# A change to a kernel

A Trainium2 kernel in raw Bass. Each change is traced through the code before it is run; then its result is given, and at the end why.

## The inputs

From the reference program:

~~~python
D_MODEL = 1024
BATCH = 1
SEQ = 512
DEPTH = 1
MIX_WIDTH = D_MODEL
GMLP_WIDTH = MIX_WIDTH // 2
RWKV_WIDTH = MIX_WIDTH - GMLP_WIDTH
HEAD_DIM = 64
GMLP_HEADS = GMLP_WIDTH // HEAD_DIM
RWKV_HEADS = RWKV_WIDTH // HEAD_DIM
CHUNK = 128
DECAY_LORA = 32
ICLR_LORA = 32
GATE_LORA = 96
RWKV_PROJ = 3 * RWKV_WIDTH + DECAY_LORA + ICLR_LORA + GATE_LORA
IN_WIDTH = 2 * GMLP_WIDTH + RWKV_PROJ
N_GROUPS = 4
EXPERTS_PER_GROUP = 8
N_EXPERTS = N_GROUPS * EXPERTS_PER_GROUP
TOP_K = 2
EXPERT_HIDDEN = 512
MOE_BLOCK = 128
RMS_EPS = 1e-6
LN_EPS = 1e-5
GN_EPS = 64e-5
DEPTH_2 = 2
PLE_DIM = 256
N_EVEN = (DEPTH_2 + 1) // 2
N_ODD = DEPTH_2 // 2
SSD_HEADS = 16
SSD_HEAD_DIM = 64
SSD_INNER = SSD_HEADS * SSD_HEAD_DIM
SSD_GROUPS = 2
SSD_HPG = SSD_HEADS // SSD_GROUPS
SSD_STATE = 128
SSD_CONV = 4
SSD_CHUNK = 128
SSD_XBC = SSD_INNER + 2 * SSD_GROUPS * SSD_STATE
SC_DIM = 1024
SC_CONV = 3
MIX_IN = SSD_INNER + SSD_XBC + SSD_HEADS + 3 * SC_DIM
MIX_OUT = SSD_INNER + SC_DIM
def setup_inputs(seed=0):
    out = dict(first_inputs(seed))
    for name, value in second_inputs(seed + 1).items():
        if name != "x":
            out[name + "_2"] = value
    return out
def setup_inputs(seed=0):
    import zlib
    import numpy as np
    out = dict(_drawn_inputs(seed))
    spreads = {}
    factors = {'ada_b': 4.974,
     'norm1_g': 3.462,
     'gmlp_ln_w': 7.621,
     'gmlp_ln_b': 29.05,
     'gmlp_bs': 3.46,
     'rwkv_w2': 6.962,
     'rwkv_a0': 2.727,
     'rwkv_k_k': 26.138,
     'rwkv_k_a': 5.449,
     'rwkv_gn_w': 27.071,
     'rwkv_gn_b': 46.335,
     'norm2_g': 3.524,
     'router_group_b': 8.0,
     'router_expert_b': 22.628,
     'ssd_conv_b_2': 8.0,
     'ssd_d_2': 4.399,
     'ssd_norm_w_2': 29.595,
     'b_qkv_2': 8.0,
     'attn_sinks_2': 8.0,
     'b_o_2': 5.052,
     'b_ple_gate_2': 8.0}
    for name, (base, spread) in spreads.items():
        noise = np.random.default_rng([zlib.crc32(name.encode()), seed]).standard_normal(out[name].shape)
        drawn = base * np.exp(spread * noise) if base else spread * noise
        out[name] = jnp.asarray(drawn.astype(out[name].dtype))
    for name, factor in factors.items():
        out[name] = (out[name] * factor).astype(out[name].dtype)
    return out
~~~

## The kernel

This version passes the check below. Parts that the changes do not touch are left out, as marked.

~~~python
from contextlib import ExitStack
import numpy as np
import concourse.bass as bass
from concourse import mybir
ALU = mybir.AluOpType
ACT = mybir.ActivationFunctionType
AX = mybir.AxisListType
F32 = mybir.dt.float32
I32 = mybir.dt.int32
F32R = mybir.dt.float32r
P = 128
SEQ = 512
D = 1024
KT = D // P
NCH = SEQ // P
HD = 64
LEVELS = 7
RAW = 4
RING = 8
UNIT = 2048
N_EXP = 32
# ... lines 22 to 32 stand in the diff
HS = FT // 2 + 1
GATE_TILES = (range(HS), range(HS, FT))
HALF_UNITS = (((0, 6), (6, 5)), ((11, 6), (17, 5)))
# ... lines 36 to 116 left out
def dense_plan():
    plan = []
    def unit(group, nk, nc, fill):
# ... lines 120 to 186 left out
FAST_NO = {u: i for i, u in enumerate(FAST)}
# ... lines 188 to 191 left out
def raw_plan():
    slot, use, before = ([None] * len(PLAN) for _ in range(3))
    last, uses = [None] * RAW, [0] * RAW
    for i, u in enumerate(LOAD_ORDER):
        g = PLAN[u][0]
        if u < FIRST_FFN:
            at = i % RAW
        else:
            first_down = g[0] == "down" and g[2:] == (1, 0)
            ways = 2 if g[0] == "gu" or (g[0] == "down" and g[2] == 0) or first_down else\
                3 if g[0] in ("down", "ple_w") else 4
            at = min(range(ways), key=lambda i: last[i])
        uses[at] += 1
        slot[u], use[u], before[u], last[at] = at, uses[at], last[at], u
    return slot, use, before
RAW_SLOT, RAW_USE, RAW_BEFORE = raw_plan()
BLOCK_KINDS = [("gu", 0), ("gu", 1), ("gu", 2), ("gu", 3), ("d", 0), ("d", 1)]
ROUND = (("gu", 0), ("gu", 2), ("d", 0), ("gu", 1), ("d", 1), ("gu", 3))
BLOCK_ORDER = [(kind, j, p - (kind == "d")) for p in range(PAIRS + 1) for kind, j in ROUND
               if 0 <= p - (kind == "d") < PAIRS]
# ... lines 212 to 218 stand in the diff
          for q in ([(*g, h) for h in range({"zv": 2, "ple_w": 4}[g[0]])] if g[0] in ("zv", "ple_w") else [g])]
GROUP_NO = {g: i for i, g in enumerate(GROUPS)}
LAST_GROUP = ("ple_g", 1, 3)
MIX_ORDER = (0, 3, 1, 2)
def aux_plan():
# ... lines 224 to 228 left out
    def two(name, d, lv):
# ... lines 230 to 254 left out
AUX_NO = {name: i for i, name in enumerate(AUX)}
# ... lines 256 to 277 left out
        self.eng, self.sem, self.n = eng, sem, 0
# ... lines 279 to 284 left out
def build(nc, x_t, params, w_dense, p_t, w_moe, out_t, stop=None):
    ctx = ExitStack()
    with ctx:
        at_byte = [SBUF_AT]
        def sb(name, cols_):
            at = at_byte[0]
            at_byte[0] += -(-cols_ * 4 // 32) * 32
            return nc.alloc_sbuf_tensor_at(name, [P, cols_], F32, offset=at)
        sem = Named(nc, ctx)
# ... lines 294 to 305 left out
        psD = ctx.enter_context(nc.psum_tensor("psD", [P, 2, 2, 512], F32))
        psA = ctx.enter_context(nc.psum_tensor("psA", [P, 4, 512], F32))
# ... lines 308 to 315 left out
        def flat(lo, n):
            return arena[:, lo:lo + n]
        def area(lo, tiles):
            return arena[:, lo:lo + tiles * SEQ].rearrange("p (k t) -> p k t", k=tiles)
        X, H, SQA, YC = area(0, 8), area(4096, 8), area(8192, 8), area(22528, 8)
# ... lines 321 to 371 left out
        def area_r(lo, tiles):
            if (lo, tiles) not in rounded:
                rounded[lo, tiles] = nc.alloc_sbuf_tensor_at(f"rounded{lo}_{tiles}", [P, tiles * SEQ], F32R,
                                                             offset=arena_at + 4 * lo)
# ... lines 376 to 426 left out
        def two_banks(name):
            at = AUX_NO[name] % 4
            assert at % 2 == 0
            return psA[:, at:at + 2, :]
        def diagonal(t, b):
            return t[32 * b:32 * b + 32].rearrange("p (j o t) -> p o j t", j=4, o=2)[:, :, :, 32 * b:32 * b + 32]
        def inverse_of(c, b):
# ... lines 434 to 450 stand in the diff
        at = [0]
        def take_small(n, *shape):
            lo = at[0]
            at[0] += n
            v = msmall[:, lo:lo + n]
            if len(shape) == 2:
                return v.rearrange("p (a b) -> p a b", a=shape[0])
            if len(shape) == 3:
                return v.rearrange("p (a b c) -> p a b c", a=shape[0], b=shape[1])
            return v
        LG, GD, GE, GV, OHG = (take_small(n, 4, n // 4) for n in (144, 16, 16, 16, 16))
        GM, GP, GS, M1, M2, E2, W1, W2, T4 = (take_small(4, 4, 1) for _ in range(9))
        SEL, D1, V8, OH1, SEL2, OH2 = (take_small(32, 4, 8) for _ in range(6))
# ... lines 464 to 473 stand in the diff
        IDT, IDV = take_small(BLOCKS + 1), take_small(BLOCKS + 1)
        BOH = take_small(8 * BLOCKS, 8, BLOCKS)
        SOH = flat(MB + 8704, 1024).rearrange("p (n t) -> p n t", n=8)
# ... lines 477 to 483 stand in the diff
        def x_tiles(b, i):
            n = KT * (P, P // 2)[i]
            return flat(16896 + 2304 * b + KT * P * i, n).rearrange("p (k t) -> p k t", k=KT)
        def h_tiles(i):
            return flat(22528 + 512 * i, (512, 256)[i]).rearrange("p (k t) -> p k t", k=4)
        def block_tile(kind, j):
            n = BLOCK_KINDS.index((kind, j))
            t = ring[:, 2 * UNIT * n:2 * UNIT * (n + 1)] if n < 4 else flat(24576 + 2 * UNIT * (n - 4), 2 * UNIT)
            return t.rearrange("p (e n) -> p e n", e=2)
# ... lines 493 to 499 left out
        gate_bank, up_bank, y_banks = psD[:, 0, 0, :], psD[:, 0, 1, :], psD[:, 1, :, :]
        x_banks, h_bank = psA[:, 0:2, :], psA[:, 2, :]
        side_bank, y_side = psA[:, 2, :], psA[:, 3, :]
        XO, SG, HO = flat(16896, 1024), HB[0], flat(22528, 512)
        FILL_BANK = {"x": psD[:, 1, :, :], "xs": psA[:, 3, :], "h": psA[:, 0, :], "hs": psA[:, 1, :]}
        def filled_in(eng, name):
            eng.wait_ge(sem("t_filled"), FILL_NO[name] + 1)
        def fill_taken(eng, name):
# ... lines 508 to 513 stand in the diff
                return FILL_BANK[what].rearrange("p b (k t) -> p (b k) t", k=4)
            if what == "h":
                return FILL_BANK[what].rearrange("p (k t) -> p k t", k=4)
            return FILL_BANK[what][:, 0:(KT if what == "xs" else 4) * 64].rearrange("p (k t) -> p k t", t=64)
        def fill_target(name):
            what, p = name
            if what[0] == "x":
                return x_tiles(p % 2, what == "xs")
            return h_tiles(what == "hs")
        def bc(ap, shape, axis):
            return ap.unsqueeze(axis).to_broadcast(shape)
        def expert_unit(e, j, tile):
            return tile, w_moe[e, j].rearrange("e p n -> p (e n)")
        def over_tile(j):
# ... lines 528 to 544 stand in the diff
            for i in range(N_FIRST, N_FIRST + 2):
                load_dense(i)
            sp_.wait_ge(sem("over_ready"), 1)
            n_over = sp_.value_load(over_i[0:1, MAX_OVER:MAX_OVER + 1], min_val=0, max_val=MAX_OVER)
            with sp_.If(n_over > 0):
                sp_.wait_ge(sem("m_used"), len(BLOCK_ORDER))
                for b in range(MAX_OVER):
                    ex = sp_.value_load(over_i[0:1, b:b + 1], min_val=0, max_val=N_EXP - 1)
                    for j in range(6):
                        if j == 4:
                            sp_.wait_ge(sem("o_gu"), b + 1)
                        dst, src = expert_unit(bass.ds(ex, 1), j, over_tile(j))
                        sp_.dma_start(dst, src).then_inc(sem("o_weights"), 16)
# ... lines 558 to 572 left out
        def scatter_side(pool, p):
            return pool.indirect_dma_start(side_rows, bass.IndirectOffsetOnAxis(ap=side_i[:, p:p + 1], axis=0),
                                           YS[1], None, bounds_check=4 * SEQ - 1, oob_is_err=False)
        def scatter(pool, e, buf):
            return pool.indirect_dma_start(pair_rows, bass.IndirectOffsetOnAxis(ap=pair_i[:, e:e + 1], axis=0),
                                           buf, None, bounds_check=2 * SEQ - 1, oob_is_err=False)
# ... lines 579 to 585 left out
        PRE2 = flat(MB + 22528, 512)
        def moe_pool(pool, step):
            partial_sum(pool, step, [SQA[:, k, :] for k in range(6)], PRE2, "sq2", 0)
# ... lines 589 to 596 stand in the diff
            step(pool.iota(DESC, [[-1, 8]], base=8, channel_multiplier=0, allow_small_or_imprecise_dtypes=True))
# ... lines 598 to 627 stand in the diff
                    pool.nop().then_inc(sem("diag"), 1)
                if p > 0:
                    scatter_pair(p - 1)
            n_over = pool.value_load(over_i[0:1, MAX_OVER:MAX_OVER + 1], min_val=0, max_val=MAX_OVER)
            with pool.If(n_over > 0):
                for b in range(MAX_OVER):
                    gather(pool, OVER + b, XG[0]).then_inc(sem("o_x"), 16)
                    pool.wait_ge(sem("o_ys"), b + 1)
                    scatter(pool, OVER + b, YS[0]).then_inc(sem("o_stored"), 16)
                    pool.wait_ge(sem("o_stored"), (b + 1) * 16)
        def moe_act(act, step, root, ahead, x_hi):
            for k in range(KT):
                act.wait_ge(sem("x_mixed"), k + 1)
                act.activation(SQA[:, k, :], X[:, k, :], ACT.Square).then_inc(sem("sq2"), 1)
# ... lines 642 to 656 left out
                    act.wait_ge(freed(n_), AUX_NO[n_] // 4 + 1)
                act.dma_start(token_rows[P * m:P * m + P, :], HT[:, m, :]).then_inc(sem("rows_out"), 16)
            def take_rows(name):
# ... lines 660 to 666 stand in the diff
                act.activation(HB[1][64:128], side_bank[0:64], ACT.Silu).then_inc(sem("silu_done"), 1)
            def y_copy(p):
                block_done(act, ("d", 1, p))
# ... lines 670 to 672 left out
                    act.wait_ge(sem("over_ready"), 1)
                act.activation(YS[0].rearrange("p (h n) -> p h n", h=2), y_banks, ACT.Copy).then_inc(sem("y_copied"), 1)
# ... lines 675 to 681 stand in the diff
                if p > 0:
# ... lines 683 to 696 stand in the diff
                    act.wait_ge(sem("o_xt"), b + 1)
                    act.activation(XO, x_banks, ACT.Copy).then_inc(sem("o_xe"), 1)
# ... lines 699 to 701 left out
                    act.activation(YS[0], y_banks, ACT.Copy).then_inc(sem("o_ys"), 1)
# ... lines 703 to 719 left out
        def moe_vector(dve, step, take, inv_sqrt, ahead, x_lo, by_token):
# ... lines 721 to 739 left out
            dve.nop().then_inc(sem("routed"), 1)
# ... lines 741 to 753 left out
            le = LG[:, :, 4:36].rearrange("p m (g e) -> p m e g", g=4)
# ... lines 755 to 759 left out
            dve.tensor_tensor(E2, M2, M1, ALU.subtract).then_inc(sem("logit_diff"), 1)
            for oh, full in ((OH1, OHA), (OH2, OHB)):
                step(dve.tensor_tensor(full, bc(OHG, [P, 4, 4, 8], 3), bc(oh, [P, 4, 4, 8], 2), ALU.mult))
            f32v = "p m g e -> p m (g e)"
            A32, B32 = OHA.rearrange(f32v), OHB.rearrange(f32v)
            step(dve.tensor_tensor(OHS, A32, B32, ALU.add))
            dve.nop().then_inc(sem("routed"), 1)
            rk = ("rank",)
            ready(dve, rk)
            inside, total = (bank(rk)[:, lo:lo + 128].rearrange("p (m e) -> p m e", m=4) for lo in (0, 128))
            for m in range(1, 4):
# ... lines 771 to 795 stand in the diff
            step(dve.tensor_tensor(BOH, bc(IOTA[:, 0:BLOCKS], [P, 8, BLOCKS], 1), bc(BLK, [P, 8, BLOCKS], 2),
                                   ALU.is_equal))
            step(dve.tensor_tensor(BOH, BOH, bc(PAIR, [P, 8, BLOCKS], 2), ALU.mult))
            for h in range(2):
# ... lines 800 to 805 stand in the diff
            step(dve.tensor_scalar(T4, E2, 1.0, None, ALU.add))
            step(dve.reciprocal(T4, T4))
            step(dve.tensor_tensor(W1, GP, T4, ALU.mult))
            step(dve.tensor_tensor(W2, W1, E2, ALU.mult))
            ix = ("idx",)
            ready(dve, ix)
            idt, idv = IDT[:, 0:BLOCKS], IDV[:, 0:BLOCKS]
            take(ix, dve.tensor_scalar(idv, bank(ix)[:, 0:BLOCKS], NONE, None, ALU.add))
            step(dve.tensor_scalar(idt, idv, float(SEQ), -float(SEQ), ALU.is_ge, ALU.mult))
# ... lines 815 to 841 stand in the diff
                if p > 0:
                    dve.wait_ge(sem("y_stored1"), 16 * p)
                dve.tensor_copy(YS[1], y_side).then_inc(sem("y_side_copied"), 1)
            def take_side_rows(name):
                filled_in(dve, name)
                dve.tensor_copy(fill_target(name), fill_source(name)).then_inc(sem(f"{name[0]}_taken"), 1)
# ... lines 848 to 864 stand in the diff
            n_over = dve.value_load(over_i[0:1, MAX_OVER:MAX_OVER + 1], min_val=0, max_val=MAX_OVER)
            with dve.If(n_over > 0):
                with dve.Fori(0, MAX_OVER) as b:
# ... lines 868 to 897 left out
        def moe_tensor(pe, aux, filled, dense, colsum, product, keep_clock, spread):
# ... lines 899 to 912 left out
            pe.wait_ge(sem("routed"), 1)
# ... lines 914 to 923 left out
            pe.wait_ge(sem("routed"), 2)
# ... lines 925 to 929 left out
            for n in range(8):
                pe.wait_ge(sem("routed"), n // 4 + 3)
# ... lines 932 to 938 left out
            def gate_up(tiles):
                for i, t in enumerate(tiles):
                    w = t.rearrange("p (k n) -> p k n", k=2)
                    for k in range(2):
                        kk_ = 2 * i + k
# ... lines 944 to 947 left out
            def down(tiles):
                for i, t in enumerate(tiles):
                    w = t.rearrange("p (k n) -> p k n", k=2)
                    for h in range(2):
                        for k in range(2):
                            kk_ = 2 * i + k
# ... lines 954 to 960 left out
            for n in range(4):
                pe.wait_ge(sem(f"aux_free{n}"), (AUX_NO[("idx",)] - n) // 4 + 1)
# ... lines 963 to 965 left out
            def fill(name):
                what, p = name
                if what[0] == "x":
                    pe.wait_ge(sem(f"xg_in{int(what == 'xs')}"), 16 * (p + 1))
                    src = XG[what == "xs"]
                    if p > 2:
                        pe.wait_ge(sem("y_copied" if what == "x" else "y_side_copied"), p - 2)
                    if p > 0:
                        fill_taken(pe, (what, p - 1))
                else:
                    pe.wait_ge(sem("h_done"), 2 * p + 1 + (what == "hs"))
                    src = HB[what == "hs"]
                    if p > 0:
                        fill_taken(pe, (what, p - 1))
                for k in range(KT if what[0] == "x" else 4):
                    rows_ = src[0:P if what in ("x", "h") else 64, P * k:P * k + P]
                    if what == "x":
                        mm = pe.transpose(FILL_BANK[what][:, k // 4, P * (k % 4):P * (k % 4) + P], rows_, ident)
                    elif what == "h":
                        mm = pe.transpose(FILL_BANK[what][:, P * k:P * k + P], rows_, ident)
                    else:
                        mm = pe.transpose(FILL_BANK[what][:, 64 * k:64 * k + 64], rows_, ident[0:64, 0:64])
                mm.then_inc(sem("t_filled"), 1)
            def four_groups(bank_, rows, weights, start, stop_):
                for g in range(4):
                    mm = pe.matmul(bank_[32 * g:32 * g + 32], rows(g), weights(g), start=start, stop=stop_)
                return mm
            def gate_up_block(j, p):
                pe.wait_ge(sem(f"m_in_gu{j}"), 16 * (p + 1))
                w = block_tile("gu", j).rearrange("p e (k n) -> p e k n", k=2)
                main, side = x_tiles(p % 2, 0), x_tiles(p % 2, 1)
# ... lines 997 to 1023 stand in the diff
                w = block_tile("d", i).rearrange("p e (k n) -> p e k n", k=2)
# ... lines 1025 to 1045 stand in the diff
            fill(("xs", 0))
# ... lines 1047 to 1053 stand in the diff
                    down_block(0, p - 1)
                gate_up_block(1, p)
                if p > 0:
# ... lines 1057 to 1067 stand in the diff
                with pe.Fori(0, MAX_OVER) as b:
                    pe.wait_ge(sem("o_x"), (b + 1) * 16)
                    x_rows(None, 0, "o_xt")
# ... lines 1071 to 1205 left out
        def second_pool(pool, step):
# ... lines 1207 to 1231 left out
            step(pool.affine_select(out=BAND[:, P:2 * P], in_=BAND[:, P:2 * P], compare_op=ALU.is_ge, fill=NEG,
                                    base=0, pattern=[[-1, P]], channel_multiplier=1))
# ... lines 1234 to 1238 left out
        def second_act(act, step, root, ahead, x_hi):
# ... lines 1240 to 1331 left out
            def layer_norm(n, root_done=lambda: None, part_done=lambda k: None):
                for k in range(KT):
                    act.wait_ge(sem("ln_c"), KT * n + k + 1)
                    act.activation(SQ2K[:, k, :], X[:, k, :], ACT.Square).then_inc(sem("ln_sq"), 1)
# ... lines 1336 to 1339 left out
                def add_bias(k):
                    part_ready(act, (("gu", "ple")[n % 2], layer), k)
                    act.activation(X[:, k, :], X[:, k, :], ACT.Identity, bias=bias[k]).then_inc(sem("ln_x"), 1)
# ... lines 1343 to 1350 left out
            for layer in range(2):
# ... lines 1352 to 1424 left out
                def plain_silu(j):
                    group_ready(act, ("gu", layer, j))
                    act.activation(SGT[j], dbank(("gu", layer, j))[:, 0, :], ACT.Silu).then_inc(sem("ffn_silu"), 1)
# ... lines 1428 to 1503 left out
        def second_vector(dve, step, take, inv_sqrt, ahead, x_lo, by_token):
# ... lines 1505 to 1537 left out
            def softplus_end(x, s_, s2, q_):
# ... lines 1539 to 1548 left out
                last = acs.rearrange("h (c t) -> h c t", c=4)[:, :, P - 1]
# ... lines 1550 to 1614 left out
            for c in (1, 2):
                for g in range(2):
                    n_ = ("stt", c, g)
                    hs_ = slice(512 * g, 512 * g + 512)
                    if c == 1:
                        first = ("stt", 0, g)
                        dve.wait_ge(freed(first), AUX_NO[first] // 4 + 1)
# ... lines 1622 to 1682 left out
            def layer_norm(n):
# ... lines 1684 to 1698 left out
                for k in range(KT + 1):
# ... lines 1700 to 1702 left out
                    if k >= 1:
                        part_hi_ready(dve, (("gu", "ple")[n % 2], layer), k - 1)
                        dve.scalar_tensor_tensor(X_P[1][:, k - 1, :], X[:, k - 1, :],
                                                 pc(f"ln_{which}_b", 8 * layer + k - 1), X_P[0][:, k - 1, :],
                                                 ALU.add, ALU.subtract).then_inc(sem("x_lo"), 1)
# ... lines 1708 to 1729 left out
            for layer in range(2):
# ... lines 1731 to 1738 left out
                def input_sums():
# ... lines 1740 to 1742 left out
                    dve.tensor_tensor(t1, xq[0][0], xq[0][1], ALU.subtract).then_inc(sem("x_sums"), 1)
                    dve.wait_ge(sem("x_sums"), 4 * layer + 1)
                    dve.scalar_tensor_tensor(t2, t1, -1.0, xq[1][1], ALU.mult, ALU.subtract).then_inc(sem("x_sums"), 1)
                    dve.tensor_tensor(t3, xq[1][1], xq[0][1], ALU.subtract).then_inc(sem("x_sums"), 1)
                    dve.wait_ge(sem("x_sums"), 4 * layer + 2)
                    dve.scalar_tensor_tensor(t4, t2, -1.0, xq[1][0], ALU.mult, ALU.subtract).then_inc(sem("x_sums"), 1)
# ... lines 1749 to 1756 left out
                def pair_lo(s, which):
                    dve.wait_ge(sem("pair_hi"), 2 * s + which + 1)
                    hi, lo_ = (G13, G24)[which][layer]
                    dve.tensor_tensor(lo_, (S13, S24)[which], hi, ALU.subtract).then_inc(sem("pair_lo"), 1)
# ... lines 1761 to 1785 left out
                def hidden_lo(s):
# ... lines 1787 to 1789 left out
                    dve.tensor_tensor(lo_, CB[s % 2][:, 0:2, :], hi, ALU.subtract).then_inc(sem("x_lo"), 1)
# ... lines 1791 to 1913 left out
        def second_tensor(pe, aux, filled, dense, colsum, weights, product, tile_of, spread_stat, keep_clock):
# ... lines 1915 to 2038 left out
            def seven_products(s, run):
                layer, (ab, dc) = layer_of(s), fast_banks(s)
                def fast(bank_, w, i, x, start):
                    for k in range(4):
                        ws = [v[:, QUARTER * i + P * k:QUARTER * i + P * k + P] for v in w]
                        xs = [v(k) for v in x]
# ... lines 2045 to 2088 left out
            for layer in range(2):
# ... lines 2090 to 2158 left out
                for half, run in enumerate(halves_of(layer)):
# ... lines 2160 to 2163 left out
                    for j in range(4):
# ... lines 2165 to 2167 left out
                        dense(("down", layer, half, j),
                              lambda k: (HID_P[0][:, k % HS, :], HID_P[1][:, k % HS, :]),
                              at=("hid", layer) if j == 0 else None, order=lambda k, half=half: FT // 2 * half + k)
# ... lines 2171 to 2175 left out
        def finish(sp_):
            ends = (2, 4, 6, 7, 8) if stop is None else (8,)
            for i, end in enumerate(ends):
                at = slice(SEQ * ends[i - 1] if i else 0, SEQ * end)
                sp_.wait_ge(sem("result"), i + 1)
                sp_.dma_start(out_t[:, at], XF[:, at]).then_inc(sem("stored"), 16)
            sp_.wait_ge(sem("stored"), 16 * len(ends))
        @block.sync
        def _(sp_):
# ... lines 2185 to 2204 left out
            for i in LOAD_ORDER[:N_FIRST]:
# ... lines 2206 to 2211 left out
                if i == last_unit(("zu", 1)) + RAW:
                    for n, h in ((1, 0), (0, 1)):
                        at = g1_at if n == 0 else g2_at
                        sp_.wait_ge(sem("units_done"), last_unit(("zu", h)) + 1)
                        sp_.dma_start(ring[:, at:at + UNIT], w_dense[len(PLAN) + n]).then_inc(sem(f"gm{n + 1}_in"), 16)
# ... lines 2217 to 2226 left out
        def _(pool):
# ... lines 2228 to 2239 left out
            step(pool.affine_select(out=strict_u, in_=strict_u, compare_op=ALU.is_gt, fill=0.0,
                                    base=0, pattern=[[1, P]], channel_multiplier=-1))
            step(pool.affine_select(out=pair[:, 1, :], in_=pair[:, 1, :], compare_op=ALU.is_ge, fill=0.0,
                                    base=0, pattern=[[1, P]], channel_multiplier=-1))
# ... lines 2244 to 2272 left out
            pool.affine_select(out=ws, in_=ws, compare_op=ALU.is_ge, fill=0.0, base=0,
                               pattern=[[0, 8], [1, P]], channel_multiplier=-1).then_inc(sem("ws_causal"), 1)
# ... lines 2275 to 2296 left out
        def _(act):
# ... lines 2298 to 2303 left out
            def cut(n):
# ... lines 2305 to 2309 left out
                src = raw_quarters(FAST_NO[u], 1, 3) if u in FAST_NO else ring_of(u, nk, nco)
                act.activation(parts_of(u, nk, nco)[0], src, ACT.Copy).then_inc(sem("w_hi"), 1)
            ahead = Ahead(cut)
            ahead.limit = last_unit(("zu", 1))
            def x_hi(dst, src, **kw):
                act.activation(dst, src, ACT.Identity if kw else ACT.Copy, **kw).then_inc(sem("x_hi"), 1)
# ... lines 2316 to 2411 left out
            def chain_copy(name, c, dst, src):
                chain_ready(act, name, c)
                act.activation(dst, src, ACT.Copy).then_inc(sem("chain_free"), 1)
# ... lines 2415 to 2469 left out
        def _(dve):
# ... lines 2471 to 2492 left out
            def cut(n):
# ... lines 2494 to 2497 left out
                src = raw_quarters(FAST_NO[u], 1, 3) if u in FAST_NO else ring_of(u, nk, nco)
                dve.tensor_tensor(lo_, src, hi, ALU.subtract).then_inc(sem("w_lo"), 1)
            ahead = Ahead(cut)
            ahead.limit = last_unit(("zu", 1))
            def x_lo(name, k, both, src):
                part_hi_ready(dve, name, k)
                dve.tensor_tensor(both[1][:, k, :], src, both[0][:, k, :], ALU.subtract).then_inc(sem("x_lo"), 1)
# ... lines 2505 to 2538 left out
            def halves(name, h, buf, first):
                ahead.enter((name, h))
                for b in range(2):
# ... lines 2542 to 2544 left out
                    dve.scalar_tensor_tensor(buf[:, j, 1:SEQ], dbank((name, h))[:, b, 0:SEQ - 1], pc("mu_r", n),
                                             buf[:, j, 1:SEQ], ALU.mult, ALU.add).then_inc(sem("shift_b"), 1)
# ... lines 2547 to 2782 left out
            def yc_lo(k, dst, src, hi):
                part_hi_ready(dve, "yc", k)
                dve.tensor_tensor(dst, src, hi, ALU.subtract).then_inc(sem("x_lo"), 1)
# ... lines 2786 to 2812 left out
            for h in range(4):
                ahead.enter(("w_out", h))
                group_ready(dve, ("w_out", h))
                for b in range(2):
                    j = 2 * h + b
                    dve.scalar_tensor_tensor(X[:, j, :], dbank(("w_out", h))[:, b, :], mod[:, 16 + j:17 + j],
                                             X[:, j, :], ALU.mult, ALU.add).then_inc(sem("x_mixed"), 1)
# ... lines 2820 to 2829 left out
        def _(pe):
# ... lines 2831 to 2898 left out
            def modulation(c, j, unit):
# ... lines 2900 to 2903 left out
                at = PCOL["c"][0]
# ... lines 2905 to 2909 left out
            def to_column(name, row, n, last):
                out = aux(name)
                pe.wait_ge(freed(last), AUX_NO[last] // 4 + 1)
# ... lines 2913 to 3028 left out
            def hs(t, h):
# ... lines 3030 to 3238 left out
    for i, (_, nk, nco, fill) in enumerate(PLAN):
# ... lines 3240 to 3255 left out
~~~

## The check

Each version is built for the chip and then run in the instruction-level simulator with its race detector on. The run must end, and the outputs must be finite and agree with the reference within bounds. A version can fail by a data race, a semaphore race, a deadlock, NaN or inf, wrong values, a read of memory that it has not written, or a refusal by the build. The simulator fills memory that was never written with NaN and refuses most reads of bytes that still belong to an earlier tile.

## Change 1, to the kernel above

~~~diff
--- before.py
+++ after.py
@@ -22,11 +22,12 @@
 N_GRP = 4
 EPG = N_EXP // N_GRP
 HID = 512
-CAP = 96
-MAX_OVER = (2 * SEQ - 1) // CAP
-SPLIT = -(-SEQ // CAP)
 PAIRS = N_EXP // 2
 LOW_ROWS = 64
+SIDE_ROWS = 32
+SIDE_SLOTS = 4
+MAX_OVER = 2 * SEQ // (LOW_ROWS + 1)
+OVER_STEPS = -(-(SEQ - LOW_ROWS) // P)
 SBUF_AT = 16512
 FF = 2816
 FT = FF // P
@@ -212,7 +213,8 @@
 BLOCK_NO = {b: i for i, b in enumerate(BLOCK_ORDER)}
 FILL_ORDER = [("x", 0), ("xs", 0)]
 for _p in range(PAIRS + 1):
-    FILL_ORDER += [(_w, _p + 1) for _w in ("x", "xs") if _p + 1 < PAIRS] + [(_w, _p - 1) for _w in ("h", "hs") if _p > 0]
+    FILL_ORDER += [(_w, _p + 1) for _w in ("x", "xs") if _p + 1 < (PAIRS if _w == "x" else SIDE_SLOTS)]
+    FILL_ORDER += [(_w, _p - 1) for _w in ("h", "hs") if 0 <= _p - 1 < (PAIRS if _w == "h" else SIDE_SLOTS)]
 FILL_NO = {name: i for i, name in enumerate(FILL_ORDER)}
 GROUPS = [q for g in dict.fromkeys(p[0] for p in PLAN)
           if g[0] != "ada" and not (g[0] == "gu" and g[2] >= PLAIN_GU)
@@ -434,17 +436,18 @@
             return INV_T[32 * b:32 * b + 32].rearrange("p (o c j i) -> p o c j i", o=2, c=NCH, j=4)[:, :, c]
         FILLED_XI = [(32, 64, 0, 32), (96, P, 64, 96)]
         FILLED_XT = [(0, 32, 32, 64), (64, 96, 96, P), (0, 64, 64, P)]
-        SIDE, OVER = PAIRS, 2 * PAIRS
+        SIDE, OVER = PAIRS, PAIRS + SIDE_SLOTS
         BLOCKS = OVER + MAX_OVER
         X0_P = parts(14336, 27648, 8)
         token_rows = nc.dram_tensor("token_rows", (SEQ, D), F32, kind="Internal").ap()
         pair_rows = nc.dram_tensor("pair_rows", (2 * SEQ, D), F32, kind="Internal").ap()
-        ints = nc.alloc_sbuf_tensor_at("ints", [P, 136], I32, offset=at_byte[0])
+        ints = nc.alloc_sbuf_tensor_at("ints", [P, 112], I32, offset=at_byte[0])
         idx = ints[:, 0:BLOCKS]
-        over_i = ints[:, 44:56]
-        pair_i = ints[:, 56:56 + BLOCKS]
-        side_i = ints[:, 100:100 + PAIRS]
-        side_in = ints[:, 116:116 + PAIRS]
+        over_i = ints[:, 36:37 + MAX_OVER]
+        pair_i = ints[:, 52:52 + BLOCKS]
+        side_i = ints[:, 88:88 + SIDE_SLOTS]
+        side_in = ints[:, 92:92 + SIDE_SLOTS]
+        order_i = ints[:, 96:96 + PAIRS]
         MB = 8192
         HT = flat(MB, 4096).rearrange("p (m d) -> p m d", m=4)
         msmall = flat(MB + 4096, 2560)
@@ -464,10 +467,11 @@
         TMP = take_small(128, 4, 8, 4)
         OHAB = take_small(256, 2, 128)
         OHA, OHB = (OHAB[:, i, :].rearrange("p (m g e) -> p m g e", m=4, g=4) for i in range(2))
+        over_at = at[0]
         OHS, RK, QQ, TA, BASE = (take_small(128, 4, 32) for _ in range(5))
         TB = take_small(256, 2, 128)
         CNT, OVB, INC, BAS, ONE = (take_small(32) for _ in range(5))
-        ROW, BLK, EO = take_small(8), take_small(8), take_small(12)
+        ROW, BLK, EO = take_small(8), take_small(8), take_small(MAX_OVER + 1)
         DESC = take_small(8)
         EID, PAIR = take_small(32), take_small(8)
         IOTA = take_small(P)
@@ -477,7 +481,11 @@
         LGT = flat(MB + 22528, 512)
         NONE = float(4 * SEQ)
         HIGH = TMP.rearrange("p m e g -> p m (e g)")
-        HALF_E, ROW0, SIDE_V = flat(32768, 32), flat(32800, 32), flat(32832, PAIRS)
+        SLOT_E, ROW0, SIDE_V = flat(32768, 32), flat(32800, 32), flat(32832, SIDE_SLOTS)
+        KEY, KEY0, RANK, ORDER = (flat(32836 + PAIRS * i, PAIRS) for i in range(4))
+        MORE, LEFT = take_small(32), take_small(32)
+        PAIR_2 = TB.rearrange("p c n -> p (c n)").rearrange("p (a b) -> p a b", a=PAIRS)
+        OVER_LE = msmall[:, over_at:over_at + 32 * MAX_OVER].rearrange("p (b e) -> p b e", e=32)
         XG = [flat(MB + 6656 + 1024 * i, 1024) for i in range(2)]
         HB = [flat(21504 + 512 * i, 512) for i in range(2)]
         YS = [flat(12800, 1024), flat(13824, 512)]
@@ -508,6 +516,10 @@
             eng.wait_ge(sem(f"{name[0]}_taken"), name[1] + 1)
         def block_done(eng, b):
             eng.wait_ge(sem("m_used"), BLOCK_NO[b] + 1)
+        def main_count(p):
+            return p + 1 + min(p, SIDE_SLOTS)
+        def side_count(p):
+            return 2 * p + 2
         def fill_source(name):
             what, p = name
             if what == "x":
@@ -528,17 +540,24 @@
             return flat(24576 + UNIT * (j % 4), UNIT)
         def moe_sync(sp_, load_dense):
             sp_.wait_ge(sem("units_done"), N_FIRST)
+            pair_weights = w_moe.rearrange("(q e) u p n -> q e u p n", e=2)
+            pair_at = {}
             def load(kind, j, p):
-                src = w_moe[2 * p:2 * p + 2, j + 4 * (kind == "d")].rearrange("e p n -> p e n")
-                sp_.dma_start(block_tile(kind, j), src).then_inc(sem(f"m_in_{kind}{j}"), 16)
+                unit = pair_weights[0:1, :, j + 4 * (kind == "d")] if p == 0 else\
+                    pair_weights[bass.ds(pair_at[p], 1), :, j + 4 * (kind == "d")]
+                sp_.dma_start(block_tile(kind, j), unit.rearrange("q e p n -> p (q e) n"))\
+                   .then_inc(sem(f"m_in_{kind}{j}"), 16)
             for j in (0, 2, 1, 3):
                 load("gu", j, 0)
             sp_.wait_ge(sem("rows_out"), 16 * 4)
             for j in range(2):
                 load("d", j, 0)
+            sp_.wait_ge(sem("routed"), 5)
             for b in BLOCK_ORDER:
                 kind, j, p = b
                 if p + 1 < PAIRS:
+                    if b == ("gu", 0, p):
+                        pair_at[p + 1] = sp_.value_load(order_i[0:1, p + 1:p + 2], min_val=0, max_val=PAIRS - 1)
                     block_done(sp_, b)
                     load(kind, j, p + 1)
             block_done(sp_, ("gu", 1, PAIRS - 1))
@@ -589,8 +608,9 @@
             pool.wait_ge(sem("moe_start"), 1)
             step(pool.iota(PAIR, [[P, 8]], base=-int(NONE), channel_multiplier=1, allow_small_or_imprecise_dtypes=True))
             step(pool.iota(EID, [[1, 32]], base=0, channel_multiplier=0, allow_small_or_imprecise_dtypes=True))
-            step(pool.iota(HALF_E, [[1, PAIRS], [0, 2]], base=0, channel_multiplier=0,
+            step(pool.iota(KEY0, [[-1, PAIRS]], base=PAIRS - 1, channel_multiplier=0,
                            allow_small_or_imprecise_dtypes=True))
+            step(pool.memset(KEY0[:, 0:1], float(4 * SEQ * PAIRS)))
             step(pool.iota(ROW0, [[0, PAIRS], [LOW_ROWS, 2]], base=0, channel_multiplier=0,
                            allow_small_or_imprecise_dtypes=True))
             step(pool.iota(IOTA, [[1, P]], base=0, channel_multiplier=0, allow_small_or_imprecise_dtypes=True))
@@ -598,30 +618,34 @@
             step(pool.memset(ONE, 1.0))
             step(pool.memset(BASE, 0.0))
             pool.nop().then_inc(sem("moe_consts"), 1)
-            pool.wait_ge(sem("routed"), 5)
+            pool.wait_ge(sem("routed"), 6)
             pool.wait_ge(sem("rows_out"), 16 * 4)
             def gather_pair(p):
                 if p > 0:
                     filled_in(pool, ("x", p - 1))
                 gather(pool, p, XG[0]).then_inc(sem("xg_in0"), 16)
+                if p >= SIDE_SLOTS:
+                    return
                 if p > 0:
                     filled_in(pool, ("xs", p - 1))
                 else:
-                    pool.wait_ge(sem("routed"), 6)
+                    pool.wait_ge(sem("routed"), 7)
                 gather_side(pool, p).then_inc(sem("xg_in1"), 16)
             def scatter_pair(p):
                 pool.wait_ge(sem("y_copied"), p + 1)
                 scatter(pool, p, YS[0]).then_inc(sem("y_stored0"), 16)
+                if p >= SIDE_SLOTS:
+                    return
                 pool.wait_ge(sem("y_side_copied"), p + 1)
                 scatter_side(pool, p).then_inc(sem("y_stored1"), 16)
             gather_pair(0)
             gather_pair(1)
-            pool.wait_ge(sem("routed"), 7)
+            pool.wait_ge(sem("routed"), 8)
             for p in range(PAIRS + 1):
                 if p + 2 < PAIRS:
                     gather_pair(p + 2)
                 elif p + 2 == PAIRS:
-                    filled_in(pool, ("xs", PAIRS - 1))
+                    filled_in(pool, ("x", PAIRS - 1))
                     for n in range(8):
                         w = (W1, W2)[n // 4].rearrange("p m a -> p (m a)")[:, n % 4:n % 4 + 1]
                         step(pool.tensor_scalar(DIAG[n], ident, w, None, ALU.mult))
@@ -660,7 +684,7 @@
                 filled_in(act, name)
                 act.activation(fill_target(name), fill_source(name), ACT.Copy).then_inc(sem(f"{name[0]}_taken"), 1)
             def silu(p):
-                act.wait_ge(sem("gu_done"), 2 * p + 1)
+                act.wait_ge(sem("gu_done"), main_count(p))
                 act.activation(HB[0], gate_bank, ACT.Silu).then_inc(sem("silu_done"), 1)
             def side_silu(p):
                 block_done(act, ("gu", 3, p))
@@ -675,7 +699,7 @@
             act.wait_ge(sem("rows_out"), 16 * 4)
             take_rows(("x", 0))
             for p in range(PAIRS):
-                if p > 0:
+                if 0 <= p - 1 < SIDE_SLOTS:
                     side_silu(p - 1)
                 if p + 1 < PAIRS:
                     take_rows(("x", p + 1))
@@ -683,14 +707,13 @@
                     take_rows(("h", p - 1))
                     y_copy(p - 1)
                 silu(p)
-            side_silu(PAIRS - 1)
             take_rows(("h", PAIRS - 1))
             ahead.limit = len(PLAN)
             ahead(N_FIRST)
             y_copy(PAIRS - 1)
             ahead(N_FIRST + 1)
             for i in range(2):
-                act.wait_ge(sem(f"y_stored{i}"), 16 * PAIRS)
+                act.wait_ge(sem(f"y_stored{i}"), 16 * (PAIRS, SIDE_SLOTS)[i])
             n_over = act.value_load(over_i[0:1, MAX_OVER:MAX_OVER + 1], min_val=0, max_val=MAX_OVER)
             with act.If(n_over > 0):
                 with act.Fori(0, MAX_OVER) as b:
@@ -771,25 +794,38 @@
                 step(dve.tensor_tensor(BASE[:, m, :], BASE[:, m - 1, :], total[:, m - 1, :], ALU.add))
             step(dve.tensor_tensor(CNT, BASE[:, 3, :], total[:, 3, :], ALU.add))
             take(rk, dve.tensor_tensor(RK, BASE, inside, ALU.add))
-            step(dve.tensor_scalar(OVB, CNT, float(CAP), None, ALU.is_gt))
-            for n in range(2, SPLIT):
-                step(dve.scalar_tensor_tensor(OVB, CNT, float(n * CAP), OVB, ALU.is_gt, ALU.add))
+            two = CNT.rearrange("p (q o) -> p q o", o=2)
+            step(dve.tensor_tensor(KEY, two[:, :, 0], two[:, :, 1], ALU.max))
+            step(dve.scalar_tensor_tensor(KEY, KEY, float(PAIRS), KEY0, ALU.mult, ALU.add))
+            step(dve.tensor_tensor(PAIR_2, bc(KEY, [P, PAIRS, PAIRS], 1), bc(KEY, [P, PAIRS, PAIRS], 2), ALU.is_gt))
+            step(dve.tensor_reduce(RANK, PAIR_2, AX.X, ALU.add))
+            step(dve.tensor_copy(SLOT_E.rearrange("p (q o) -> p q o", o=2), bc(RANK, [P, PAIRS, 2], 2)))
+            step(dve.tensor_scalar(MORE, SLOT_E, float(SIDE_SLOTS), float(SIDE_ROWS), ALU.is_lt, ALU.mult))
+            step(dve.scalar_tensor_tensor(LEFT, CNT, -float(LOW_ROWS), MORE, ALU.add, ALU.subtract))
+            step(dve.tensor_scalar(OVB, LEFT, 0.0, None, ALU.is_gt))
+            for n in range(1, OVER_STEPS):
+                step(dve.scalar_tensor_tensor(OVB, LEFT, float(n * P), OVB, ALU.is_gt, ALU.add))
             step(dve.tensor_tensor_scan(INC, ONE, OVB, 0.0, ALU.mult, ALU.add))
             step(dve.tensor_tensor(BAS, INC, OVB, ALU.subtract))
-            step(dve.scalar_tensor_tensor(BAS, HALF_E, -1.0, BAS, ALU.mult, ALU.add))
+            step(dve.scalar_tensor_tensor(BAS, SLOT_E, -1.0, BAS, ALU.mult, ALU.add))
             step(dve.tensor_scalar(BAS, BAS, float(OVER - 1 - SIDE), None, ALU.add))
-            step(dve.tensor_scalar(QQ, RK, float(CAP), None, ALU.is_ge))
-            for n in range(2, SPLIT):
-                step(dve.scalar_tensor_tensor(QQ, RK, float(n * CAP), QQ, ALU.is_ge, ALU.add))
+            step(dve.tensor_scalar(HIGH, RK, float(LOW_ROWS), None, ALU.is_ge))
+            step(dve.scalar_tensor_tensor(BASE, HIGH, -float(LOW_ROWS), bc(ROW0, [P, 4, 32], 1), ALU.mult, ALU.add))
+            step(dve.tensor_scalar(MORE, MORE, float(LOW_ROWS), None, ALU.add))
+            step(dve.tensor_tensor(OHS, RK, bc(MORE, [P, 4, 32], 1), ALU.subtract))
+            step(dve.tensor_scalar(QQ, OHS, 0.0, None, ALU.is_ge))
+            for n in range(1, OVER_STEPS):
+                step(dve.scalar_tensor_tensor(QQ, OHS, float(n * P), QQ, ALU.is_ge, ALU.add))
             step(dve.tensor_tensor(TA, QQ, bc(BAS, [P, 4, 32], 1), ALU.add))
             step(dve.scalar_tensor_tensor(TA, QQ, 0.0, TA, ALU.is_gt, ALU.mult))
-            step(dve.tensor_scalar(HIGH, RK, float(LOW_ROWS), None, ALU.is_ge))
             step(dve.scalar_tensor_tensor(TA, HIGH, float(SIDE), TA, ALU.mult, ALU.add))
-            step(dve.tensor_tensor(TA, TA, bc(HALF_E, [P, 4, 32], 1), ALU.add))
-            step(dve.scalar_tensor_tensor(BASE, HIGH, -float(LOW_ROWS), bc(ROW0, [P, 4, 32], 1), ALU.mult, ALU.add))
-            step(dve.scalar_tensor_tensor(BASE, QQ, 0.0, BASE, ALU.is_equal, ALU.mult))
-            step(dve.scalar_tensor_tensor(RK, QQ, -float(CAP), RK, ALU.mult, ALU.add))
+            step(dve.tensor_tensor(TA, TA, bc(SLOT_E, [P, 4, 32], 1), ALU.add))
             step(dve.tensor_tensor(RK, RK, BASE, ALU.add))
+            step(dve.scalar_tensor_tensor(RK, QQ, 0.0, RK, ALU.is_equal, ALU.mult))
+            step(dve.scalar_tensor_tensor(OHS, QQ, -float(P), OHS, ALU.mult, ALU.add))
+            step(dve.tensor_scalar(OHS, OHS, float(P), None, ALU.add))
+            step(dve.scalar_tensor_tensor(OHS, QQ, 0.0, OHS, ALU.is_gt, ALU.mult))
+            step(dve.tensor_tensor(RK, RK, OHS, ALU.add))
             for value, chosen in ((TA, BLK), (RK, ROW)):
                 step(dve.tensor_tensor(TB, OHAB, bc(value.rearrange("p m e -> p (m e)"), [P, 2, P], 1), ALU.mult))
                 step(dve.tensor_reduce(chosen, TB.rearrange("p c (m e) -> p (c m) e", m=4), AX.X, ALU.add))
@@ -800,6 +836,11 @@
                 hs_ = slice(4 * h, 4 * h + 4)
                 dve.tensor_tensor(SOH[:, hs_, :], bc(IOTA, [P, 4, P], 1), bc(ROW[:, hs_], [P, 4, P], 2), ALU.is_equal)\
                    .then_inc(sem("routed"), 1)
+            step(dve.tensor_tensor(PAIR_2, bc(RANK, [P, PAIRS, PAIRS], 1), bc(EID[:, 0:PAIRS], [P, PAIRS, PAIRS], 2),
+                                   ALU.is_equal))
+            step(dve.tensor_tensor(PAIR_2, PAIR_2, bc(EID[:, 0:PAIRS], [P, PAIRS, PAIRS], 1), ALU.mult))
+            step(dve.tensor_reduce(ORDER, PAIR_2, AX.X, ALU.add))
+            dve.tensor_copy(order_i, ORDER).then_inc(sem("routed"), 1)
             dve.wait_ge(sem("logit_exp"), 2)
             step(dve.tensor_reduce(GS, GE, AX.X, ALU.add))
             step(dve.reciprocal(GP, GS))
@@ -815,27 +856,29 @@
             step(dve.tensor_tensor(idx, idt, idv, ALU.add))
             step(dve.tensor_copy(pair_i, idv))
             dve.nop().then_inc(sem("routed"), 1)
-            dve.tensor_copy(side_in[0:32], idx[0:32, SIDE:SIDE + PAIRS])
-            dve.tensor_copy(side_in[32:64], idx[64:96, SIDE:SIDE + PAIRS]).then_inc(sem("routed"), 1)
+            dve.tensor_copy(side_in[0:32], idx[0:32, SIDE:SIDE + SIDE_SLOTS])
+            dve.tensor_copy(side_in[32:64], idx[64:96, SIDE:SIDE + SIDE_SLOTS]).then_inc(sem("routed"), 1)
             for q in range(4):
                 at_q = slice(32 * (q - q % 2), 32 * (q - q % 2) + 32)
-                step(dve.tensor_scalar(SIDE_V[32 * q:32 * q + 32], idv[at_q, SIDE:SIDE + PAIRS], 2.0, float(q % 2),
+                step(dve.tensor_scalar(SIDE_V[32 * q:32 * q + 32], idv[at_q, SIDE:SIDE + SIDE_SLOTS], 2.0, float(q % 2),
                                        ALU.mult, ALU.add))
             dve.tensor_copy(side_i, SIDE_V).then_inc(sem("routed"), 1)
             def overflow_blocks():
-                le = BOH.rearrange("p c n -> p (c n)")[:, 0:32 * MAX_OVER].rearrange("p (b e) -> p b e", e=32)
-                step(dve.tensor_tensor(le, bc(INC, [P, MAX_OVER, 32], 1), bc(EID[:, 0:MAX_OVER], [P, MAX_OVER, 32], 2),
+                step(dve.tensor_tensor(OVER_LE, bc(INC, [P, MAX_OVER, 32], 1), bc(EID[:, 0:MAX_OVER], [P, MAX_OVER, 32], 2),
                                        ALU.is_le))
-                step(dve.tensor_reduce(EO[:, 0:MAX_OVER], le, AX.X, ALU.add))
+                step(dve.tensor_reduce(EO[:, 0:MAX_OVER], OVER_LE, AX.X, ALU.add))
                 step(dve.tensor_scalar(EO[:, 0:MAX_OVER], EO[:, 0:MAX_OVER], float(N_EXP - 1), None, ALU.min))
                 step(dve.tensor_copy(EO[:, MAX_OVER:MAX_OVER + 1], INC[:, 31:32]))
                 dve.tensor_copy(over_i[:, 0:MAX_OVER + 1], EO[:, 0:MAX_OVER + 1]).then_inc(sem("over_ready"), 1)
             def hidden_rows(p):
-                dve.wait_ge(sem("gu_done"), 2 * p + 2)
-                dve.wait_ge(sem("silu_done"), 2 * p + 1)
+                if p < SIDE_SLOTS:
+                    dve.wait_ge(sem("gu_done"), side_count(p))
+                else:
+                    block_done(dve, ("gu", 3, p))
+                dve.wait_ge(sem("silu_done"), main_count(p))
                 dve.tensor_tensor(HB[0], HB[0], up_bank, ALU.mult).then_inc(sem("h_done"), 1)
             def side_hidden(p):
-                dve.wait_ge(sem("silu_done"), 2 * p + 2)
+                dve.wait_ge(sem("silu_done"), side_count(p))
                 dve.tensor_tensor(HB[1][0:64], HB[1][64:128], side_bank[64:128], ALU.mult).then_inc(sem("h_done"), 1)
             def y_side_copy(p):
                 block_done(dve, ("d", 1, p))
@@ -848,17 +891,14 @@
             overflow_blocks()
             take_side_rows(("xs", 0))
             for p in range(PAIRS):
-                if p > 0:
+                if 0 <= p - 1 < SIDE_SLOTS:
                     side_hidden(p - 1)
-                if p + 1 < PAIRS:
+                if p + 1 < SIDE_SLOTS:
                     take_side_rows(("xs", p + 1))
-                if p > 0:
+                if 0 <= p - 1 < SIDE_SLOTS:
                     take_side_rows(("hs", p - 1))
                     y_side_copy(p - 1)
                 hidden_rows(p)
-            side_hidden(PAIRS - 1)
-            take_side_rows(("hs", PAIRS - 1))
-            y_side_copy(PAIRS - 1)
             ahead.limit = len(PLAN)
             ahead(N_FIRST + 1)
             dve.wait_ge(sem("over_ready"), 1)
@@ -997,27 +1037,29 @@
                 first, last = j == 0, j == 3
                 if first:
                     fill_taken(pe, ("x", p))
-                    fill_taken(pe, ("xs", p))
                 if first and p > 0:
-                    pe.wait_ge(sem("silu_done"), 2 * p - 1)
+                    pe.wait_ge(sem("silu_done"), main_count(p - 1))
                 for k in range(2):
                     mm = four_groups(gate_bank, lambda g: main[:, 2 * j + k, 32 * g:32 * g + 32],
                                      lambda g: w[:, g // 2, k, 0:HID], first and k == 0, last and k == 1)
                 if last:
                     mm.then_inc(sem("gu_done"), 1)
                 if first and p > 0:
-                    pe.wait_ge(sem("h_done"), 2 * p - 1)
+                    pe.wait_ge(sem("h_done"), main_count(p - 1))
                 for k in range(2):
                     mm = four_groups(up_bank, lambda g: main[:, 2 * j + k, 32 * g:32 * g + 32],
                                      lambda g: w[:, g // 2, k, HID:2 * HID], first and k == 0, last and k == 1)
-                if last:
-                    mm.then_inc(sem("gu_done"), 1)
-                if first and p > 0:
-                    pe.wait_ge(sem("h_done"), 2 * p)
-                for k in range(2):
-                    mm = four_groups(side_bank, lambda g: side[:, 2 * j + k, 32 * (g % 2):32 * (g % 2) + 32],
-                                     lambda g: w[:, g % 2, k, HID * (g // 2):HID * (g // 2) + HID],
-                                     first and k == 0, last and k == 1)
+                if p < SIDE_SLOTS:
+                    if last:
+                        mm.then_inc(sem("gu_done"), 1)
+                    if first:
+                        fill_taken(pe, ("xs", p))
+                    if first and p > 0:
+                        pe.wait_ge(sem("h_done"), side_count(p - 1))
+                    for k in range(2):
+                        mm = four_groups(side_bank, lambda g: side[:, 2 * j + k, 32 * (g % 2):32 * (g % 2) + 32],
+                                         lambda g: w[:, g % 2, k, HID * (g // 2):HID * (g // 2) + HID],
+                                         first and k == 0, last and k == 1)
                 mm.then_inc(sem("m_used"), 1)
             def down_block(i, p):
                 pe.wait_ge(sem(f"m_in_d{i}"), 16 * (p + 1))
@@ -1025,21 +1067,25 @@
                 main, side = h_tiles(0), h_tiles(1)
                 if i == 0:
                     fill_taken(pe, ("h", p))
-                    fill_taken(pe, ("hs", p))
+                    if p < SIDE_SLOTS:
+                        fill_taken(pe, ("hs", p))
                     if p + 2 < PAIRS:
                         fill_taken(pe, ("x", p + 2))
+                    if p + 2 < SIDE_SLOTS:
                         fill_taken(pe, ("xs", p + 2))
                     if p > 0:
                         pe.wait_ge(sem("y_copied"), p)
+                    if 0 < p < SIDE_SLOTS:
                         pe.wait_ge(sem("y_side_copied"), p)
                 for k in range(2):
                     kk_ = 2 * i + k
                     for n in range(2):
-                        four_groups(y_banks[:, n, :], lambda g: main[:, kk_, 32 * g:32 * g + 32],
-                                    lambda g: w[:, g // 2, k, 512 * n:512 * n + 512], kk_ == 0, kk_ == 3)
-                    mm = four_groups(y_side, lambda g: side[:, kk_, 32 * (g // 2):32 * (g // 2) + 32],
-                                     lambda g: w[:, g // 2, k, 512 * (g % 2):512 * (g % 2) + 512],
-                                     kk_ == 0, kk_ == 3)
+                        mm = four_groups(y_banks[:, n, :], lambda g: main[:, kk_, 32 * g:32 * g + 32],
+                                         lambda g: w[:, g // 2, k, 512 * n:512 * n + 512], kk_ == 0, kk_ == 3)
+                    if p < SIDE_SLOTS:
+                        mm = four_groups(y_side, lambda g: side[:, kk_, 32 * (g // 2):32 * (g // 2) + 32],
+                                         lambda g: w[:, g // 2, k, 512 * (g % 2):512 * (g % 2) + 512],
+                                         kk_ == 0, kk_ == 3)
                 mm.then_inc(sem("m_used"), 1)
             keep_clock(y_banks[:, 0, :], 5)
             fill(("x", 0))
@@ -1047,7 +1093,7 @@
             for p in range(PAIRS):
                 gate_up_block(0, p)
                 for what, q in (("x", p + 1), ("xs", p + 1), ("h", p - 1), ("hs", p - 1)):
-                    if 0 <= q < PAIRS:
+                    if 0 <= q < (PAIRS if what in ("x", "h") else SIDE_SLOTS):
                         fill((what, q))
                 gate_up_block(2, p)
                 if p > 0:
@@ -1057,11 +1103,10 @@
                     down_block(1, p - 1)
                 gate_up_block(3, p)
             fill(("h", PAIRS - 1))
-            fill(("hs", PAIRS - 1))
             for j in range(2):
                 down_block(j, PAIRS - 1)
             pe.wait_ge(sem("y_copied"), PAIRS)
-            pe.wait_ge(sem("y_side_copied"), PAIRS)
+            pe.wait_ge(sem("y_side_copied"), SIDE_SLOTS)
             pe.wait_ge(sem("over_ready"), 1)
             n_over = pe.value_load(over_i[0:1, MAX_OVER:MAX_OVER + 1], min_val=0, max_val=MAX_OVER)
             with pe.If(n_over > 0):
~~~

### Trace

Step 1. The diff, hunk by hunk.
- Constants: `CAP` and `SPLIT` go; `SIDE_ROWS = 32`, `SIDE_SLOTS = 4`, `MAX_OVER = 1024 // 65 = 15` and `OVER_STEPS = ceil(448/128) = 4` arrive.
- `FILL_ORDER`: "xs" and "hs" exist only for p < 4.
- `OVER = 20`, `BLOCKS = 35`; `ints` is cut into new ranges, with `order_i`.
- `msmall`: `over_at`, `EO` of 16, `MORE`, `LEFT`; arena scraps `SLOT_E`, `KEY`, `KEY0`, `RANK`, `ORDER`.
- `main_count(p) = p + 1 + min(p, 4)` and `side_count(p) = 2p + 2`.
- Sync: the pair weights go through `order_i`, after `routed` 5.
- Pool: `KEY0` constants, `routed` waits raised by one, side gathers and scatters only for p < 4.
- ScalarE: `silu`, `side_silu`, end waits.
- VectorE: ranking and overflow arithmetic, `order_i`, `hidden_rows`, `side_hidden`, loop bounds.
- TensorE: `gate_up_block`, `down_block`, fill loop and end waits.

Step 2. Space. `ints`: idx 0:35, over_i 36:52, pair_i 52:87, side_i 88:92, side_in 92:96, order_i 96:112 of 112. No two overlap. `msmall`: 144+64+36+192 = 436, TMP 564, OHAB 820 (`over_at`), five of 128 give 1460, TB 1716, five of 32 give 1876, ROW and BLK 1892, EO 1908, DESC 1916, EID and PAIR 1956, IOTA 2084, IDT and IDV 2156, BOH 2436, MORE and LEFT 2500, in the listed takes. That is under 2560. The scraps end at 32836 + 64 = 32900 where they used to end at 32848; the arena's size is in omitted lines, so this stays open.

Step 3. Does `OVER_LE` overwrite live data? It covers 820 to 1300, that is OHS, RK, QQ and part of TA. It is written in `overflow_blocks`, after ROW and BLK have been reduced from TA and RK on the same engine through `step`. INC and EID lie at 1716 and above, so they survive.

Step 4. Ranking. `KEY = max * 16 + KEY0`. `KEY0` is 15 - q, and 32768 for q = 0, so pair 0 always gets rank 0, which matches the static load at p = 0. The largest key is about 41,000, exact in fp32, and keys are distinct. `RANK[a]` counts the b with `KEY[b] > KEY[a]`: a permutation. `ORDER[a]` sums b where `RANK[b] == a`: its inverse. The axes agree: axis 1 broadcast varies along the last dim, axis 2 along the middle one.

Step 5. `routed`: two nops give 2, the SOH halves 3 and 4, `order_i` 5, the idx nop 6, side_in 7, side_i 8. Sync waits for 5 before `value_load(order_i...)`. Pool waits for 6 before `gather`, 7 before the side gather, 8 before scatters. The TensorE waits up to `n // 4 + 3` = 4 still mean the SOH halves. All match.

Step 6. Counts of `gu_done`. For p < 4 there are two increments per pair, giving 1,2 then 3,4 up to 7,8; p = 4 ends at 9 through the later `mm.then_inc(sem("m_used"), 1)` split, with the gate part giving 9. `main_count(4) = 9`, `main_count(5) = 10`. For p ≥ 4 `hidden_rows` instead takes `block_done(dve, ("gu", 3, p))`, which covers the up bank. `silu_done`: silu(0) 1, side_silu(0) 2, ... side_silu(3) 8, silu(4) 9, silu(5) 10. It agrees with `main_count`.

Step 7. Counts of `h_done`. VectorE: hidden_rows(0) 1, side_hidden(0) 2, hidden_rows(1) 3, ... hidden_rows(3) 7, side_hidden(3) 8, hidden_rows(4) 9, hidden_rows(5) 10, hidden_rows(6) 11, ... hidden_rows(15) 20. The bank waits in `gate_up_block` use `main_count(p - 1)`, the side bank's `side_count(p - 1)`, and fit. Who else waits on this semaphore? `fill`, which no hunk touches, still has `pe.wait_ge(sem("h_done"), 2 * p + 1 + (what == "hs"))`.
- ("h", 0): waits 1, given by hidden_rows(0).
- ("h", 3): waits 7, given by hidden_rows(3); ("hs", 3): waits 8, side_hidden(3).
- ("h", 4): waits 9, given by hidden_rows(4).
- ("h", 5): waits 11, but hidden_rows(5) gives only 10.
- ("h", 15): waits 31, while the pair loop gives 20 in all.

Step 8. Can the eleventh increment come while TensorE waits at ("h", 5)? TensorE issues this fill in its trip p = 6: `gate_up_block(0, 6)`, then fill ("x", 7), then fill ("h", 5). The eleventh increment is hidden_rows(6), which first does `block_done(dve, ("gu", 3, 6))`. That block is `gate_up_block(3, 6)`, issued by TensorE at the end of trip 6, after the blocked fill. TensorE waits, and its queue does not start matmuls out of program order. Further `h_done` increments in the overflow part would come only after the VectorE pair loop, which cannot end. The cycle closes on every schedule.

Step 9. Does anything stop TensorE earlier? Trip 4: `fill_taken(pe, ("xs", p))` and `y_side_copied` waits are under `p < SIDE_SLOTS`, so none asks for a side that does not exist. Down block p = 2: `("x", 4)` is taken by ScalarE, no "xs" is asked. Fill ("h", 4) in trip 5 waits `fill_taken(("h", 3))`, given. Fill ("x", 7) in trip 6 waits `y_copied` 5; y_copy(4) follows d1 of pair 4 in trip 5, so it arrives. Fill numbers: PE's order per trip is x, xs, h, hs with the same bounds as `FILL_ORDER`, so `filled_in` is right. These places let the run reach trip 6.

Step 10. Pool and the tail. Pool's DIAG write now waits `("x", PAIRS - 1)`, the last fill reading XG[0], and XG[1] was last read by ("xs", 3), whose fill is earlier. ScalarE waits `y_stored1` for 16 * 4, which four scatters supply. The side bank at p ≥ 4 is unused. No earlier failure shows here.

Step 11. Weighing. The arena scraps are open but small. The certain fault is the stale count in `fill`: TensorE waits for `h_done` 11 where only 10 can exist until TensorE itself goes on. VectorE, ScalarE, Pool and Sync then stall behind it. No output is stored before this point, so no value comparison is reached. The forecast is a deadlock at the fill of ("h", 5), found by the build or by the simulator.

Verdict before the run: it deadlocks (chance of passing: 3 in 100).

### Result

The version deadlocked.

~~~text
DeadlockException: Deadlock detected!
simulate(): machine quiescent with 6 timeline(s) still parked — deadlock:
  Core 0: DVE waits for PE, PE waits for DVE.
  The program has branches, so an instruction said to be still to come may never run.
  Core 0: DVE is stuck at I-6202 (EventSemaphore, just before kernel.py:879): m_used (Sem119) is 35 and must be >= 40. PE I-11888 (Matmult, kernel.py:1031) would add 1, but comes 20 instructions after I-11867, where PE is stuck; 60 more instructions would add to it.
  Core 0: PE is stuck at I-11867 (EventSemaphore, just before kernel.py:1025): h_done (Sem241) is 10 and must be >= 11. DVE I-6203 (TensorTensor, kernel.py:879) would add 1, but comes 1 instruction after I-6202, where DVE is stuck; 9 more instructions would add to it.
  Core 0: ACT is stuck at I-3127 (Activation, kernel.py:685): t_filled (Sem145) is 21 and must be >= 22. PE I-11871 (Matmult, kernel.py:1025) would add 1, but comes 4 instructions after I-11867, where PE is stuck; 18 more instructions would add to it.
  Core 0: SP is stuck at I-21915 (FusedRegOps, just before kernel.py:548): m_used (Sem119) is 35 and must be >= 36. PE I-11888 (Matmult, kernel.py:1031) would add 1, but comes 20 instructions after I-11867, where PE is stuck; 60 more instructions would add to it.
  Core 0: PL is stuck at I-2062 (RegisterMove, just before kernel.py:596): y_copied (Sem146) is 5 and must be >= 6. ACT I-3130 (Activation, kernel.py:698) would add 1, but comes 2 instructions after I-3127, where ACT is stuck; 10 more instructions would add to it.
~~~

## Trying a fix

Steps 7 and 8 found this fault. PE stands at I-11867 in the fill of ("h", 5), where `2 * p + 1` asks for `h_done` 11 and `hidden_rows(5)` leaves 10. DVE at I-6202 needs `m_used` 40 from `gate_up_block(3, 6)`, behind that fill. The fill must use `main_count` and `side_count`.

~~~diff
--- before.py
+++ after.py
@@ -1014,5 +1014,5 @@
                         fill_taken(pe, (what, p - 1))
                 else:
-                    pe.wait_ge(sem("h_done"), 2 * p + 1 + (what == "hs"))
+                    pe.wait_ge(sem("h_done"), side_count(p) if what == "hs" else main_count(p))
                     src = HB[what == "hs"]
                     if p > 0:
~~~

The wait for ("h", p) becomes 1, 3, 5, 7, 9, then 10 up to 20, exactly the value `hidden_rows(p)` leaves; ("hs", p) keeps 2 to 8. No later count is borrowed, so `HB` is complete at each transpose. The other printed pair waits match. The risk is a second fault hidden behind trip 6: the overflow blocks and the tail stand partly in left-out lines, and the arena scraps end at 32900. Chance of passing: 79 in 100.

The patched version passed the check.

The run confirms the one-line repair: the kernel now runs to its end. The overflow blocks run only if `n_over > 0`, and the pass does not show whether they ran; it was not run on a chip. It cures the fault and gives up no overlap and no part of the change. "The fill must use `main_count` and `side_count`" is too strict: for p < 4 `main_count(p) + (what == "hs")` gives the same side counts. No other printed wait on `h_done` needs mending.

## Why change 1 failed

The rule, from the code and the message, is that a wait must be met by increments that do not depend on what the waiter issues after that wait. In the earlier kernel every pair ran both `hidden_rows` and `side_hidden`, so `2 * p + 1` was exact for all pairs. The Trainium skill's page "Debugging Trainium Hangs" lists unsatisfiable waits as a cause of hangs, so a chip would hang too (not run).

The trace in hindsight. The forecast was right: step 7 found the stale count and step 8 closed the cycle. One step is false in part. Step 6 says "p = 4 ends at 9 through the later `mm.then_inc(sem("m_used"), 1)` split"; the ninth `gu_done` comes from `mm.then_inc(sem("gu_done"), 1)` after the gate matmuls, and the other line raises only `m_used`.

Step 8 on the overflow part and step 10 on `DIAG` rest on left-out lines; the message's one plus nine remaining increments reach the 20 of the pair loop. The arena doubt of step 2 is settled by the patched version.

To carry over. When a change makes some increments of a shared semaphore conditional, recompute every wait on that semaphore, including those in helpers that no hunk touches, for the first trip where the condition is false and for the trips after it: here `("h", 4)` still fits with 9, and `("h", 5)` is the first that does not.
